# A change to a kernel

A Trainium2 kernel in Tile. Each change is traced through the code before it is run; then its result is given, and at the end why.

## The inputs

From the reference program:

~~~python
D_MODEL = 2048
BATCH = 1
SEQ = 512
DEPTH = 1
N_MIXERS = 2
GRID_W = 64
NA_HEADS = 16
NA_HEAD_DIM = D_MODEL // NA_HEADS
WIN_H = 8
WIN_W = 16
ML_PROJ_FACTOR = 2
ML_INNER = ML_PROJ_FACTOR * D_MODEL
ML_HEADS = 4
ML_HEAD_DIM = ML_INNER // ML_HEADS
ML_QKV_BLOCK = 4
ML_CONV_K = 4
ML_CHUNK = 64
MLP_HIDDEN = 4 * D_MODEL
RMS_EPS = 1e-6
LN_EPS = 1e-5
kernel_name = 'hybrid_natten_mlstm_encoder'
_drawn_inputs = setup_inputs
def setup_inputs(seed: int = 0) -> dict:
    key = jax.random.key(seed)
    ks = iter(jax.random.split(key, 32))
    nrm = lambda shape, s: jax.random.normal(next(ks), shape, jnp.float32) * s
    n_a = (DEPTH + N_MIXERS - 1) // N_MIXERS
    n_m = DEPTH // N_MIXERS
    D, I, NH = D_MODEL, ML_INNER, ML_HEADS
    f_bias = jnp.tile(jnp.linspace(3.0, 6.0, NH, dtype=jnp.float32), 2)
    return {
        'x': nrm((BATCH, SEQ, D), 1.0),
        'norm_mix': 1.0 + nrm((DEPTH, D), 0.02),
        'norm_mlp': 1.0 + nrm((DEPTH, D), 0.02),
        'na_w_qkv': nrm((n_a, D, 3 * D), D ** -0.5),
        'na_q_gain': 1.0 + nrm((n_a, NA_HEAD_DIM), 0.02),
        'na_k_gain': 1.0 + nrm((n_a, NA_HEAD_DIM), 0.02),
        'na_rel_bias': nrm((n_a, NA_HEADS, 2 * WIN_H - 1, 2 * WIN_W - 1), 0.1),
        'na_w_o': nrm((n_a, D, D), D ** -0.5),
        'ml_w_up': nrm((n_m, D, 2 * I), D ** -0.5),
        'ml_conv_w': nrm((n_m, ML_CONV_K, I), ML_CONV_K ** -0.5),
        'ml_conv_b': nrm((n_m, I), 0.02),
        'ml_w_q': nrm((n_m, I // ML_QKV_BLOCK, ML_QKV_BLOCK, ML_QKV_BLOCK), ML_QKV_BLOCK ** -0.5),
        'ml_w_k': nrm((n_m, I // ML_QKV_BLOCK, ML_QKV_BLOCK, ML_QKV_BLOCK), ML_QKV_BLOCK ** -0.5),
        'ml_w_v': nrm((n_m, I // ML_QKV_BLOCK, ML_QKV_BLOCK, ML_QKV_BLOCK), ML_QKV_BLOCK ** -0.5),
        'ml_w_ig': nrm((n_m, 3 * I, 2 * NH), (3 * I) ** -0.5),
        'ml_b_ig': nrm((n_m, 2 * NH), 0.1),
        'ml_w_fg': nrm((n_m, 3 * I, 2 * NH), (3 * I) ** -0.5),
        'ml_b_fg': f_bias[None, :] + nrm((n_m, 2 * NH), 0.1),
        'ml_out_norm': 1.0 + nrm((n_m, I), 0.02),
        'ml_skip': 1.0 + nrm((n_m, I), 0.02),
        'ml_w_down': nrm((n_m, I, D), I ** -0.5),
        'mlp_w1': nrm((DEPTH, D, MLP_HIDDEN), D ** -0.5),
        'mlp_w2': nrm((DEPTH, MLP_HIDDEN, D), MLP_HIDDEN ** -0.5),
    }
def setup_inputs(seed=0):
    import zlib
    import numpy as np
    out = dict(_drawn_inputs(seed))
    spreads = {}
    factors = {'norm_mix': 8.0,
     'norm_mlp': 8.889,
     'na_q_gain': 8.0,
     'na_k_gain': 8.0,
     'na_rel_bias': 3.809}
    for name, (base, spread) in spreads.items():
        noise = np.random.default_rng([zlib.crc32(name.encode()), seed]).standard_normal(out[name].shape)
        drawn = base * np.exp(spread * noise) if base else spread * noise
        out[name] = __import__('jax').numpy.asarray(drawn.astype(out[name].dtype))
    for name, factor in factors.items():
        out[name] = (out[name] * factor).astype(out[name].dtype)
    return out
~~~

## The kernel

This version passes the check below. Lines that stand in the diff are not repeated here, as marked.

~~~python
from contextlib import ExitStack
import numpy as np
import concourse.bass as bass
import concourse.tile as tile
from concourse import mybir
from concourse.masks import make_identity
from concourse._compat import with_exitstack
F32 = mybir.dt.float32
F32R = mybir.dt.float32r
AF = mybir.ActivationFunctionType
ALU = mybir.AluOpType
AX = mybir.AxisListType
P = 128
T = 512
D = 2048
KT = D // P
ROWS, COLS = 8, 64
HEADS = 16
WIN_W = 16
# ... lines 20 to 47 stand in the diff
    res = ctx.enter_context(tc.tile_pool(name="res", bufs=KT))
# ... lines 49 to 63 stand in the diff
    ones_r = {}
    for n in (P, D):
        tmp = ttile(f"ones_{n}")
        nc.vector.memset(tmp[:, :P], 1.0 / n)
        ones_r[n] = const.tile([P, P], F32R, name=f"ones_r_{n}")
# ... lines 69 to 102 stand in the diff
        side.append((pos[0] + lag, fn))
    def run_side(until):
        while True:
            due = sorted((s for s in side if s[0] <= until), key=lambda s: s[0])
            if not due:
                return
            for s in due:
# ... lines 110 to 408 stand in the diff
    }
    nc = bacc.Bacc("TRN2", target_bir_lowering=False, num_devices=1)
    arrays, args = {}, []
    for name, v in ins.items():
# ... lines 413 to 420 stand in the diff
~~~

## The check

Each version is built for the chip and then run in the instruction-level simulator with its race detector on. The run must end, and the outputs must be finite and agree with the reference within bounds. A version can fail by a data race, a semaphore race, a deadlock, NaN or inf, wrong values, a read of memory that it has not written, or a refusal by the build. The simulator fills memory that was never written with NaN and refuses most reads of bytes that still belong to an earlier tile. Tile gives a tile its slot at its first write; tiles of one tag take their slots in the order in which the code first writes them, while other ready work may be reordered; a deadlock over slots is found when the kernel is built. The race detector takes semaphore waits and drains, with what follows from them, as order. Queue order serves between TensorE's matmuls and transposes, except in the row-tile case below; on another engine it does not order a compute instruction's write after an earlier compute instruction's read, whatever the distance. It also counts as data races, when nothing orders them, two engines on one PSUM bank and 32-partition quadrant, reads included; two matmuls from different row tiles of one tiling mode into one bank and quadrant; and two Pool instructions in which different Q7 cores both read or both write the same 16 partitions, the cores being counted from each operand's start partition. A wait on an engine's compute instruction covers its earlier compute instructions. Most reads of SBUF or PSUM bytes last written under another tensor's name are refused, padding included.

## Change 1, to the kernel above

~~~diff
--- before.py
+++ after.py
@@ -20,28 +20,21 @@
 HID = 8192
 NCH = HID // D
 QB = 4
-CPB = COLS // QB
-NPC = 4
-KTP = KT // NPC
-BW = 48 * ROWS
+NG = D // T
 EPS = 1e-6
 SCALE = float(P) ** -0.5
 NEG = -3.0e38
-def window_masks():
-    def mask(block, first, width):
-        m = np.full((P, width * ROWS), NEG, np.float32)
-        for cl in range(CPB):
-            c0 = min(max(block * CPB + cl - WIN_W // 2, 0), COLS - WIN_W) - first
-            m[cl * ROWS:(cl + 1) * ROWS, c0 * ROWS:(c0 + WIN_W) * ROWS] = 0.0
-        return m
-    return np.concatenate([mask(0, 0, 32), mask(3, 32, 32)], axis=1), mask(1, 0, 48)
+KEYS = ((0, 3), (0, 1), (1, 2), (2, 3))
+REACH = ((0, 1), (1, 2), (2, 3), (3, 0))
+SPAN = ((0, 192, 64), (64, 320, 0), (192, 448, 0), (320, 512, 0))
 class Unit:
-    def __init__(self, name, src, act, done, early=False):
-        self.name, self.src, self.act, self.done, self.early = name, src, act, done, early
-        self.raw, self.parts, self.ps, self.piece = {}, {}, None, None
+    def __init__(self, name, src, act, done, kind):
+        self.name, self.src, self.act, self.done, self.kind = name, src, act, done, kind
+        self.n = KT // 4 if kind == "narrow" else KT
+        self.raw, self.parts, self.ps = {}, {}, None
+        self.load, self.before, self.after = None, None, None
 @with_exitstack
-def natten_mlp_kernel(ctx, tc, x, norm_mix, norm_mlp, w_qkv, q_gain, k_gain, bias, mask_ends, mask_inner,
-                      w_o, w1, w2, out):
+def natten_mlp_kernel(ctx, tc, x_t, gains, w_qkv, bias, w_o, w1, w2, out_t):
     nc = tc.nc
     const = ctx.enter_context(tc.tile_pool(name="const", bufs=1))
     act = ctx.enter_context(tc.tile_pool(name="act", bufs=KT))
@@ -49,15 +42,32 @@
     work = ctx.enter_context(tc.tile_pool(name="work", bufs=32))
     raw = ctx.enter_context(tc.tile_pool(name="raw", bufs=5))
     hl = ctx.enter_context(tc.tile_pool(name="hl", bufs=4))
-    small = ctx.enter_context(tc.tile_pool(name="small", bufs=4))
-    pmm = ctx.enter_context(tc.tile_pool(name="pmm", bufs=3, space=bass.MemoryType.PSUM))
-    pat = ctx.enter_context(tc.tile_pool(name="pat", bufs=5, space=bass.MemoryType.PSUM))
+    small = ctx.enter_context(tc.tile_pool(name="small", bufs=8))
+    psum = ctx.enter_context(tc.tile_pool(name="psum", bufs=8, space=bass.MemoryType.PSUM))
     def wtile(name, dt=F32):
         return work.tile([P, T], dt, tag="w", name=name)
     def bank(name):
-        return pat.tile([P, T], F32, tag="b", name=name)
+        return psum.tile([P, T], F32, tag="b", name=name)
     def ttile(name):
-        return small.tile([P, T], F32, tag="t", name=name, bufs=1)
+        return small.tile([P, T], F32, tag="t", name=name, bufs=2)
+    def pair(in_act, name):
+        if in_act:
+            return (act.tile([P, T], F32R, tag="h", name=f"{name}h"), act.tile([P, T], F32R, tag="l", name=f"{name}l"))
+        return wtile(f"{name}h", F32R), wtile(f"{name}l", F32R)
+    def split(src, name, in_act=False, gain=None):
+        h, l = pair(in_act, name)
+        if gain is None:
+            nc.scalar.activation(h, src, AF.Copy)
+            nc.vector.tensor_tensor(out=l, in0=src, in1=h.bitcast(F32), op=ALU.subtract)
+        else:
+            nc.scalar.activation(h, src, AF.Copy, scale=gain)
+            nc.vector.scalar_tensor_tensor(out=l, in0=src, scalar=gain, in1=h.bitcast(F32),
+                                           op0=ALU.mult, op1=ALU.subtract)
+        return h, l
+    gain = const.tile([P, 2 * KT + 2], F32, name="gain")
+    nc.scalar.dma_start(out=gain, in_=gains)
+    g_mix, g_mlp = gain[:, :KT], gain[:, KT:2 * KT]
+    g_q, g_k = gain[:, 2 * KT:2 * KT + 1], gain[:, 2 * KT + 1:]
     nc.scalar.preload_act_table_set("natural_log_exp_and_others")
     ident = const.tile([P, P], F32, name="ident")
     make_identity(nc, ident)
@@ -69,34 +79,6 @@
         nc.vector.tensor_copy(out=ones_r[n], in_=tmp[:, :P])
     eps = const.tile([P, 1], F32, name="eps")
     nc.vector.memset(eps, EPS)
-    g_mix = const.tile([P, KT], F32, name="g_mix")
-    g_mlp = const.tile([P, KT], F32, name="g_mlp")
-    g_q = const.tile([P, 1], F32, name="g_q")
-    g_k = const.tile([P, 1], F32, name="g_k")
-    for dst, src in ((g_mix, norm_mix), (g_q, q_gain), (g_k, k_gain), (g_mlp, norm_mlp)):
-        nc.gpsimd.dma_start(out=dst, in_=src.rearrange("(k p) -> p k", p=P))
-    x_v = x.rearrange("(r j c) d -> j c r d", r=ROWS, j=QB)
-    out_v = out.rearrange("(r j c) d -> j c r d", r=ROWS, j=QB)
-    def transposed(srcs, name):
-        ps = bank(name)
-        for j, s in enumerate(srcs):
-            nc.tensor.transpose(out=ps[:, j * P:(j + 1) * P], in_=s, identity=ident)
-        return ps
-    def pair(in_act, name):
-        if in_act:
-            return (act.tile([P, T], F32R, tag="h", name=f"{name}h"), act.tile([P, T], F32R, tag="l", name=f"{name}l"))
-        return wtile(f"{name}h", F32R), wtile(f"{name}l", F32R)
-    def split(src, name, in_act=False):
-        h, l = pair(in_act, name)
-        nc.scalar.activation(h, src, AF.Copy)
-        nc.vector.tensor_tensor(out=l, in0=src, in1=h.bitcast(F32), op=ALU.subtract)
-        return h, l
-    def split_gain(src, gain, name, in_act=False):
-        h, l = pair(in_act, name)
-        nc.scalar.activation(h, src, AF.Copy, scale=gain)
-        nc.vector.scalar_tensor_tensor(out=l, in0=src, scalar=gain, in1=h.bitcast(F32),
-                                       op0=ALU.mult, op1=ALU.subtract)
-        return h, l
     side = []
     pos = [0]
     def later(lag, fn):
@@ -110,299 +92,298 @@
                 side.remove(s)
                 s[1]()
     def load_raw(u, i):
-        if u.early:
-            t = work.tile([P, KTP, P], F32, tag="w", name=f"w_{u.name}_{i}")
-            nc.sync.dma_start(out=t, in_=u.src[i * KTP * P:(i + 1) * KTP * P].rearrange("(k p) n -> p k n", p=P))
-            u.raw[i] = t
-        elif i % 2 == 0:
-            t = raw.tile([P, 2 * KTP, P], F32, tag="raw", name=f"w_{u.name}_{i}")
-            nc.sync.dma_start(out=t, in_=u.src[i * KTP * P:(i + 2) * KTP * P].rearrange("(k p) n -> p k n", p=P))
-            u.raw[i], u.raw[i + 1] = t[:, :KTP], t[:, KTP:]
+        if i % 2:
+            return
+        t = raw.tile([P, 2, T], F32, tag="raw", name=f"w_{u.name}_{i}")
+        if u.load is not None and i == 0:
+            for m in range(2):
+                u.load(m)
+                nc.sync.dma_start(out=t[:, m], in_=u.src[m * P:(m + 1) * P])
+        elif u.kind != "narrow":
+            nc.sync.dma_start(out=t, in_=u.src[i * P:(i + 2) * P].rearrange("(k p) n -> p k n", p=P))
+        else:
+            nc.sync.dma_start(out=t.rearrange("p a (k n) -> p (a k) n", n=P),
+                              in_=u.src[i * T:(i + 2) * T].rearrange("(k p) n -> p k n", p=P))
+        if u.load is not None and i:
+            u.load(i)
+            u.load(i + 1)
+        u.raw[i], u.raw[i + 1] = t[:, 0], t[:, 1]
     def split_raw(u, i):
-        h = hl.tile([P, KTP, P], F32R, tag="wh", name=f"wh_{u.name}_{i}")
-        l = hl.tile([P, KTP, P], F32R, tag="wl", name=f"wl_{u.name}_{i}")
+        h = hl.tile([P, T], F32R, tag="wh", name=f"wh_{u.name}_{i}")
+        l = hl.tile([P, T], F32R, tag="wl", name=f"wl_{u.name}_{i}")
         s = u.raw.pop(i)
         nc.scalar.activation(h, s, AF.Copy)
         nc.vector.tensor_tensor(out=l, in0=s, in1=h.bitcast(F32), op=ALU.subtract)
         u.parts[i] = (h, l)
     def multiply(u, i):
         if u.ps is None:
-            u.ps = pmm.tile([P, T], F32, tag="mm", name=f"mm_{u.name}")
-        h, l = u.parts.pop(i)
-        for kk in range(KTP):
-            k = i * KTP + kk
+            u.ps = [bank(f"mm_{u.name}_{j}") for j in range(1 if u.kind == "narrow" else 4)]
+        wh, wl = u.parts.pop(i)
+        for n in range(4):
+            c = slice(n * P, (n + 1) * P)
+            k, ps = (4 * i + n, u.ps[0]) if u.kind == "narrow" else (i, u.ps[n])
             ah, al = u.act[k]
-            nc.tensor.matmul(out=u.ps, lhsT=h[:, kk, :], rhs=ah, start=(k == 0), stop=False)
-            nc.tensor.matmul(out=u.ps, lhsT=h[:, kk, :], rhs=al, start=False, stop=False)
-            nc.tensor.matmul(out=u.ps, lhsT=l[:, kk, :], rhs=ah, start=False, stop=(k == KT - 1))
+            if u.kind == "tokens":
+                ops = ((ah[:, c], wh), (ah[:, c], wl), (al[:, c], wh))
+            else:
+                ops = ((wh[:, c], ah), (wh[:, c], al), (wl[:, c], ah))
+            for m, (a, b) in enumerate(ops):
+                nc.tensor.matmul(out=ps, lhsT=a, rhs=b, start=(k == 0 and m == 0), stop=(k == KT - 1 and m == 2))
     def run(chunks):
-        AHEAD, LOAD = 3, 10
+        AHEAD, LOAD = 3, 9
         loaded = prepared = 0
-        for n, (u, i, before) in enumerate(chunks):
-            if before is not None:
-                before()
+        for n, (u, i) in enumerate(chunks):
             while loaded < min(n + LOAD + 1, len(chunks)):
-                load_raw(*chunks[loaded][:2])
+                load_raw(*chunks[loaded])
                 loaded += 1
+            if u.before is not None:
+                u.before(i)
             while prepared < min(n + AHEAD + 1, len(chunks)):
-                split_raw(*chunks[prepared][:2])
+                split_raw(*chunks[prepared])
                 prepared += 1
             multiply(u, i)
             pos[0] += 1
-            if u.piece is not None:
-                u.piece(i)
-            if i == NPC - 1 and u.early:
-                later(0, lambda u=u: u.done(u.ps))
-            elif i == NPC - 1:
+            if u.after is not None:
+                u.after(i)
+            if i == u.n - 1:
                 u.done(u.ps)
             run_side(pos[0])
-    def rsqrt_mean(sq, n, name, r, then, lag=2, in_act=False):
-        sh, sl = split(sq, f"sq_{name}", in_act)
-        def sums():
+    rstd = const.tile([P, T], F32, name="rstd")
+    def inverse_rms(sq, n, name, then, lag=2, in_act=False):
+        sh, sl = split(sq, f"{name}s", in_act)
+        def finish():
             ms = bank(f"ms_{name}")
             nc.tensor.matmul(out=ms, lhsT=ones_r[n], rhs=sh, start=True, stop=False)
             nc.tensor.matmul(out=ms, lhsT=ones_r[n], rhs=sl, start=False, stop=True)
-            y = act.tile([P, T], F32, tag="h", name=f"y_{name}") if in_act else wtile(f"y_{name}")
+            if in_act:
+                y, r = (act.tile([P, T], F32, tag=t, name=f"{name}{t}") for t in "hl")
+            else:
+                y, r = wtile(f"{name}y"), wtile(f"{name}n")
             nc.scalar.activation(y, ms, AF.Ln, bias=eps)
             nc.scalar.activation(y, y, AF.Exp, scale=-0.5)
             nc.vector.scalar_tensor_tensor(out=r, in0=y, scalar=-0.5, in1=y, op0=ALU.mult, op1=ALU.mult)
             nc.vector.scalar_tensor_tensor(out=r, in0=ms, scalar=eps, in1=r, op0=ALU.add, op1=ALU.mult)
             nc.vector.scalar_tensor_tensor(out=r, in0=r, scalar=1.5, in1=y, op0=ALU.add, op1=ALU.mult)
-            if then is not None:
-                then()
-        later(lag, sums)
-    xa = []
-    sqa = const.tile([P, T], F32, name="sqa")
-    rstd = const.tile([P, T], F32, tag="rstd", name="rstd")
-    def add_squares(k, src, sq):
-        nc.scalar.activation(sqa if k == 0 else sq, src, AF.Square)
+            then(y, r)
+        later(lag, finish)
+    xa, xt = [], {}
+    sq_sum = const.tile([P, T], F32, name="sq_sum")
+    r_mix = const.tile([P, QB], F32, name="r_mix")
+    def load_x(k):
+        xt[k] = wtile(f"x_{k}")
+        nc.sync.dma_start(out=xt[k], in_=x_t[k * P:(k + 1) * P])
+    def enter_x(k):
+        xa.append(split(xt[k], f"x{k}", in_act=True, gain=g_mix[:, k:k + 1]))
+    def add_square(k, total, src, sq):
+        nc.scalar.activation(sq if k else total, src, AF.Square)
         if k:
-            nc.gpsimd.tensor_tensor(out=sqa, in0=sqa, in1=sq, op=ALU.add)
-    xt = {}
-    def load_x(n):
+            nc.gpsimd.tensor_tensor(out=total, in0=total, in1=sq, op=ALU.add)
+    def keep_rstd(y, r):
+        nc.scalar.activation(rstd, r, AF.Copy)
+        ps = bank("r_mix")
         for j in range(QB):
-            xt[n, j] = wtile(f"x_{n}_{j}")
-            nc.scalar.dma_start(out=xt[n, j], in_=x_v[j, :, :, n * T:(n + 1) * T])
-    def enter_x(n):
-        def go():
-            for m in range(KTP):
-                k = n * KTP + m
-                ps = transposed([xt[n, j][:, m * P:(m + 1) * P] for j in range(QB)], f"xt_{k}")
-                xa.append(split_gain(ps, g_mix[:, k:k + 1], f"x{k}", in_act=True))
-                add_squares(k, ps, wtile(f"xsq_{k}") if k else None)
-            if n == 3:
-                rsqrt_mean(sqa, D, "x", rstd, None)
-        return go
-    masks = [wtile("mask_ends"), wtile("mask_inner")]
+            nc.tensor.transpose(out=ps[:, j * P:(j + 1) * P], in_=r[:, j * P:(j + 1) * P], identity=ident)
+        nc.vector.tensor_copy(out=r_mix, in_=ps[:, ::P])
+    oa = [None] * HEADS
+    heads_out = []
+    vs = {}
     bts = {}
+    def enter_heads(h0, h1):
+        for h in range(h0, h1):
+            oa[h] = split(heads_out[h], f"oa_{h}", in_act=True)
     def load_bias(h):
         if h < HEADS:
             bts[h] = wtile(f"bt_{h}")
-            nc.gpsimd.dma_start(out=bts[h][:, :BW], in_=bias[h])
-    oa = [None] * HEADS
+            nc.sync.dma_start(out=bts[h], in_=bias[h])
+    def v_done(g):
+        def done(ps):
+            vs[g] = [split(ps[j], f"v{g}_{j}", gain=r_mix[:, j:j + 1]) for j in range(QB)]
+        return done
     class Head:
         def __init__(self, h):
             self.h = h
-        def qk_done(self, which, gain):
+            self.p = {}
+        def normed(self, which, gain, then=None):
             def done(ps):
                 name = f"{which}{self.h}"
                 q = wtile(f"{name}r")
-                nc.vector.tensor_tensor(out=q, in0=ps, in1=rstd, op=ALU.mult)
+                nc.vector.tensor_tensor(out=q, in0=ps[0], in1=rstd, op=ALU.mult)
                 sq = wtile(f"{name}s")
                 nc.scalar.activation(sq, q, AF.Square)
-                r = wtile(f"{name}n")
-                def then():
-                    nc.vector.scalar_tensor_tensor(out=r, in0=q, scalar=gain, in1=r, op0=ALU.mult, op1=ALU.mult)
-                    setattr(self, which, split(r, name))
-                rsqrt_mean(sq, P, name, r, then)
+                def norm(y, r):
+                    cut = 64 if which == "q" else 0
+                    for dst, src in ((slice(cut, T), slice(0, T - cut)), (slice(0, cut), slice(T - cut, T))):
+                        if src.start < T:
+                            nc.vector.scalar_tensor_tensor(out=y[:, dst], in0=q[:, src], scalar=gain, in1=r[:, src],
+                                                           op0=ALU.mult, op1=ALU.mult)
+                    setattr(self, which, split(y, name))
+                inverse_rms(sq, P, name, norm)
+                if then is not None:
+                    then()
             return done
-        def v_done(self, ps):
+        def attend(self):
+            load_bias(self.h + 1)
+            later(3, lambda: self.scores(0))
+            later(4, lambda: self.scores(1))
+            later(6, self.transposed)
+            later(8, self.mix)
+        def scores(self, n):
             h = self.h
-            self.vt = wtile(f"vt_{h}")
-            nc.vector.tensor_tensor(out=self.vt, in0=ps, in1=rstd, op=ALU.mult)
-            self.bm = [wtile(f"bm_{h}_{i}") for i in range(2)]
-            bt = bts.pop(h)
-            me, mi = masks
-            nc.vector.tensor_tensor(out=self.bm[0][:, :256], in0=me[:, :256], in1=bt[:, 128:384], op=ALU.add)
-            nc.vector.tensor_tensor(out=self.bm[0][:, 256:], in0=me[:, 256:], in1=bt[:, 0:256], op=ALU.add)
-            nc.vector.tensor_tensor(out=self.bm[1][:, :BW], in0=mi[:, :BW], in1=bt[:, :BW], op=ALU.add)
-            load_bias(h + 1)
-            self.p = {}
-            later(1, self.values)
-            later(1, lambda: self.scores(0, ((0, 0, 256, 0), (3, 256, 256, 256))))
-            later(2, lambda: self.scores(1, ((1, 0, 384, 0),)))
-            later(3, lambda: self.scores(2, ((2, 128, 384, 0),)))
-            later(6, self.probabilities)
-            later(8, self.mix)
-        def values(self):
-            pv = transposed([self.vt[:, j * P:(j + 1) * P] for j in range(QB)], f"pv_{self.h}")
-            self.v = split(pv, f"v{self.h}")
-        def scores(self, n, blocks):
-            h, width = self.h, sum(w for _, _, w, _ in blocks)
             s = bank(f"s_{h}_{n}")
-            for b, k0, w, o in blocks:
-                q, k = ([z[:, b * P:(b + 1) * P] for z in self.q], [z[:, k0:k0 + w] for z in self.k])
-                nc.tensor.matmul(out=s[:, o:o + w], lhsT=q[0], rhs=k[0], start=True, stop=False)
-                nc.tensor.matmul(out=s[:, o:o + w], lhsT=q[0], rhs=k[1], start=False, stop=False)
-                nc.tensor.matmul(out=s[:, o:o + w], lhsT=q[1], rhs=k[0], start=False, stop=True)
-            m = len(blocks)
+            for i in range(2):
+                b = 2 * n + i
+                q = [z[:, b * P:(b + 1) * P] for z in self.q]
+                if b == 0:
+                    k = [z.rearrange("p (n m) -> p n m", m=P)[:, 0::3, :] for z in self.k]
+                else:
+                    k = [z[:, (b - 1) * P:(b + 1) * P] for z in self.k]
+                o = s[:, i * 256:(i + 1) * 256]
+                nc.tensor.matmul(out=o, lhsT=q[0], rhs=k[0], start=True, stop=False)
+                nc.tensor.matmul(out=o, lhsT=q[0], rhs=k[1], start=False, stop=False)
+                nc.tensor.matmul(out=o, lhsT=q[1], rhs=k[0], start=False, stop=True)
             t = wtile(f"t_{h}_{n}")
-            nc.vector.scalar_tensor_tensor(out=t[:, :width], in0=s[:, :width], scalar=SCALE,
-                                           in1=self.bm[min(n, 1)][:, :width], op0=ALU.mult, op1=ALU.add)
-            st = small.tile([P, 6], F32, tag="st", name=f"st_{h}_{n}", bufs=8)
-            nc.vector.tensor_reduce(out=st[:, 0:m], in_=t[:, :width].rearrange("p (b k) -> p b k", b=m),
-                                    axis=AX.X, op=ALU.max, negate=True)
-            for i, (_, _, w, o) in enumerate(blocks):
-                nc.scalar.activation(t[:, o:o + w], t[:, o:o + w], AF.Exp, bias=st[:, i:i + 1],
-                                     accum_out=st[:, 2 + i:3 + i])
-            nc.vector.reciprocal(out=st[:, 4:4 + m], in_=st[:, 2:2 + m])
-            for i, (b, _, w, o) in enumerate(blocks):
-                nc.vector.tensor_scalar(out=t[:, o:o + w], in0=t[:, o:o + w], scalar1=st[:, 4 + i:5 + i],
-                                        scalar2=None, op0=ALU.mult)
-                self.p[b] = t[:, o:o + w]
-        def probabilities(self):
+            halves = [t[:, i * 256:(i + 1) * 256] for i in range(2)]
+            if n == 0:
+                nc.vector.scalar_tensor_tensor(out=t, in0=s, scalar=SCALE, in1=bts[h], op0=ALU.mult, op1=ALU.add)
+            else:
+                bt = bts.pop(h)
+                for i in range(2):
+                    nc.vector.scalar_tensor_tensor(out=halves[i], in0=s[:, i * 256:(i + 1) * 256], scalar=SCALE,
+                                                   in1=bt[:, 256:], op0=ALU.mult, op1=ALU.add)
+            st = small.tile([P, 6], F32, tag="st", name=f"st_{h}_{n}")
+            nc.vector.tensor_reduce(out=st[:, 0:2], in_=t.rearrange("p (b k) -> p b k", b=2), axis=AX.X, op=ALU.max,
+                                    negate=True)
+            for i in range(2):
+                nc.scalar.activation(halves[i], halves[i], AF.Exp, bias=st[:, i:i + 1], accum_out=st[:, 2 + i:3 + i])
+            nc.vector.reciprocal(out=st[:, 4:6], in_=st[:, 2:4])
+            for i in range(2):
+                nc.vector.tensor_scalar(out=halves[i], in0=halves[i], scalar1=st[:, 4 + i:5 + i], scalar2=None,
+                                        op0=ALU.mult)
+                self.p[2 * n + i] = halves[i]
+        def transposed(self):
             h, p = self.h, self.p
-            tiles = ((1, (0, 1, 2)), (2, (1, 2, 3)), (0, (0, 1)), (3, (2, 3)))
-            first = (0, 0, 1, 2)
             self.pt = []
-            ps = None
-            for n, blocks in tiles:
-                if n != 3:
-                    ps, o = bank(f"pt_{h}_{n}"), 0
-                o0 = o
-                for b in blocks:
-                    k = (n - first[b]) * P
-                    nc.tensor.transpose(out=ps[:, o:o + P], in_=p[b][:, k:k + P], identity=ident)
-                    o += P
-                self.pt.append((n, blocks[0] * P, o0, o))
-                if n != 0:
-                    ph = wtile(f"ph_{h}_{n}", F32R)
-                    pl = wtile(f"pl_{h}_{n}", F32R)
-                    nc.scalar.activation(ph[:, :o], ps[:, :o], AF.Copy)
-                    nc.vector.tensor_tensor(out=pl[:, :o], in0=ps[:, :o], in1=ph[:, :o].bitcast(F32), op=ALU.subtract)
-                    if n == 3:
-                        self.pt[2] += (ph, pl)
-                    self.pt[-1] += (ph, pl)
+            for n in range(2):
+                ps = bank(f"pt_{h}_{n}")
+                for i in range(2):
+                    tile_ = 2 * n + i
+                    for m, b in enumerate(REACH[tile_]):
+                        key = KEYS[b].index(tile_) * P
+                        nc.tensor.transpose(out=ps[:, (2 * i + m) * P:(2 * i + m + 1) * P], in_=p[b][:, key:key + P],
+                                            identity=ident)
+                ph, pl = split(ps, f"p{h}_{n}")
+                self.pt += [(ph[:, :256], pl[:, :256]), (ph[:, 256:], pl[:, 256:])]
         def mix(self):
             h = self.h
             o = bank(f"o_{h}")
-            vh, vl = self.v
-            for i, (n, q0, o0, o1, ph, pl) in enumerate(self.pt):
-                dst = o[:, q0:q0 + o1 - o0]
-                vs = slice(n * P, (n + 1) * P)
-                last = i == len(self.pt) - 1
-                nc.tensor.matmul(out=dst, lhsT=vh[:, vs], rhs=ph[:, o0:o1], start=(i == 0), stop=False, skip_group_check=True)
-                nc.tensor.matmul(out=dst, lhsT=vh[:, vs], rhs=pl[:, o0:o1], start=False, stop=False, skip_group_check=True)
-                nc.tensor.matmul(out=dst, lhsT=vl[:, vs], rhs=ph[:, o0:o1], start=False, stop=last, skip_group_check=True)
+            c = slice((h % 4) * P, (h % 4 + 1) * P)
+            for n, (ph, pl) in enumerate(self.pt):
+                vh, vl = (z[:, c] for z in vs[h // 4][n])
+                q0, q1, off = SPAN[n]
+                ph, pl, dst = ph[:, off:off + q1 - q0], pl[:, off:off + q1 - q0], o[:, q0:q1]
+                for m, (a, b) in enumerate(((vh, ph), (vh, pl), (vl, ph))):
+                    nc.tensor.matmul(out=dst, lhsT=a, rhs=b, start=(n + m == 0), stop=(n == 3 and m == 2),
+                                     skip_group_check=True)
             r = res.tile([P, T], F32, tag="r", name=f"at_{h}")
             nc.scalar.activation(r, o, AF.Copy)
             heads_out.append(r)
             if h == HEADS - 1:
                 enter_heads(h, HEADS)
-    heads_out = []
-    def enter_heads(h0, h1):
-        for h in range(h0, h1):
-            oa[h] = split(heads_out[h], f"oa_{h}", in_act=True)
-    head_units = []
-    for h in range(HEADS):
-        hd = Head(h)
-        early = h == 0
-        head_units.append([
-            Unit(f"q{h}", w_qkv[:, h * P:(h + 1) * P], xa, hd.qk_done("q", g_q), early),
-            Unit(f"k{h}", w_qkv[:, D + h * P:D + (h + 1) * P], xa, hd.qk_done("k", g_k), early),
-            Unit(f"v{h}", w_qkv[:, 2 * D + h * P:2 * D + (h + 1) * P], xa, hd.v_done, early),
-        ])
-    head_units[-1][2].piece = lambda i: enter_heads(i * KTP, min((i + 1) * KTP, HEADS - 1))
-    xb, acc, xr = [], [], {}
-    def o_done(f):
+    units = []
+    for g in range(NG):
+        u = Unit(f"v{g}", w_qkv[:, 2 * D + g * T:2 * D + (g + 1) * T], xa, v_done(g), "tokens")
+        units.append(u)
+        for h in range(4 * g, 4 * g + 4):
+            hd = Head(h)
+            units.append(Unit(f"q{h}", w_qkv[:, h * P:(h + 1) * P], xa, hd.normed("q", g_q), "narrow"))
+            units.append(Unit(f"k{h}", w_qkv[:, D + h * P:D + (h + 1) * P], xa, hd.normed("k", g_k, hd.attend), "narrow"))
+    def enter_ahead(i):
+        for k in ((0, 1) if i == 0 else (i + 1,) if i + 1 < KT else ()):
+            enter_x(k)
+        if i == KT // 2:
+            load_bias(0)
+    def squares(i):
+        add_square(i, sq_sum, xt[i], xt[i])
+        if i == KT - 1:
+            inverse_rms(sq_sum, D, "x", keep_rstd, lag=1)
+    units[0].after = squares
+    units[0].load = load_x
+    units[0].before = enter_ahead
+    units[-1].after = lambda i: later(1, lambda: enter_heads(4 * i, min(4 * i + 4, HEADS - 1)))
+    acc, xb = [], []
+    def load_residual(g):
+        def before(i):
+            if i == 0:
+                for f in range(4 * g, 4 * g + 4):
+                    acc.append(res.tile([P, T], F32, tag="r", name=f"acc_{f}"))
+                    nc.sync.dma_start(out=acc[f], in_=x_t[f * P:(f + 1) * P])
+        return before
+    def o_done(g):
         def done(ps):
-            px = transposed([xr[f][:, j * P:(j + 1) * P] for j in range(QB)], f"px_{f}")
-            t = ttile(f"xt_{f}")
-            nc.scalar.activation(t, px, AF.Copy)
-            a = res.tile([P, T], F32, tag="r", name=f"acc_{f}")
-            nc.vector.tensor_tensor(out=a, in0=ps, in1=t, op=ALU.add)
-            xb.append(split_gain(a, g_mlp[:, f:f + 1], f"a{f}"))
-            add_squares(f, a, ttile(f"asq_{f}") if f else None)
-            acc.append(a)
-            if f == KT - 1:
-                rsqrt_mean(sqa, D, "a", rstd2, None, lag=3, in_act=True)
+            for f in range(4 * g, 4 * g + 4):
+                nc.vector.tensor_tensor(out=acc[f], in0=ps[f % 4], in1=acc[f], op=ALU.add)
+                xb.append(split(acc[f], f"a{f}", gain=g_mlp[:, f:f + 1]))
+                add_square(f, sq_sum, acc[f], ttile(f"asq_{f}") if f else None)
+            if g == NG - 1:
+                inverse_rms(sq_sum, D, "a", keep_rstd2, lag=3, in_act=True)
         return done
-    rstd2 = rstd
-    def load_xr(f):
-        def go():
-            xr[f] = raw.tile([P, T], F32, tag="xr", name=f"xr_{f}", bufs=1)
-            for j in range(QB):
-                nc.sync.dma_start(out=xr[f][:, j * P:(j + 1) * P], in_=x_v[j, :, :, f * P:(f + 1) * P])
-        return go
-    o_units = [Unit(f"o{f}", w_o[:, f * P:(f + 1) * P], oa, o_done(f)) for f in range(KT)]
+    def keep_rstd2(y, r):
+        nc.scalar.activation(rstd, r, AF.Copy)
+    for g in range(NG):
+        u = Unit(f"o{g}", w_o[:, g * T:(g + 1) * T], oa, o_done(g), "wide")
+        u.before = load_residual(g)
+        units.append(u)
     ha = {}
-    def h_done(c, n):
+    def h_done(c):
         def done(ps):
-            z = ttile(f"z_{c}_{n}")
-            nc.vector.scalar_tensor_tensor(out=z, in0=ps, scalar=0.0, in1=rstd2, op0=ALU.max, op1=ALU.mult)
-            nc.scalar.activation(z, z, AF.Square)
-            ha[c].append(split(z, f"ha_{c}_{n}", in_act=True))
+            for s in ps:
+                z = ttile(f"z_{c}_{len(ha[c])}")
+                nc.vector.scalar_tensor_tensor(out=z, in0=s, scalar=0.0, in1=rstd, op0=ALU.max, op1=ALU.mult)
+                nc.scalar.activation(z, z, AF.Square)
+                ha[c].append(split(z, f"ha_{c}_{len(ha[c])}", in_act=True))
         return done
-    def y_done(c, f):
+    def y_done(c, f0):
         def done(ps):
-            nc.vector.tensor_tensor(out=acc[f], in0=acc[f], in1=ps, op=ALU.add)
-            if c < NCH - 1:
-                return
-            py = transposed([acc[f][:, j * P:(j + 1) * P] for j in range(QB)], f"py_{f}")
-            y = ttile(f"y_{f}")
-            nc.scalar.activation(y, py, AF.Copy)
-            for j in range(QB):
-                nc.scalar.dma_start(out=out_v[j, :, :, f * P:(f + 1) * P], in_=y[:, j * P:(j + 1) * P])
+            for f, s in enumerate(ps, f0):
+                nc.vector.tensor_tensor(out=acc[f], in0=acc[f], in1=s, op=ALU.add)
+                if c == NCH - 1:
+                    nc.sync.dma_start(out=out_t[f * P:(f + 1) * P], in_=acc[f])
         return done
-    mlp_units = []
     for c in range(NCH):
         ha[c] = []
-        for n in range(KT):
-            col = (c * KT + n) * P
-            mlp_units.append(Unit(f"h{c}_{n}", w1[:, col:col + P], xb, h_done(c, n)))
-        for f in range(KT):
-            mlp_units.append(Unit(f"y{c}_{f}", w2[c * D:(c + 1) * D, f * P:(f + 1) * P], ha[c], y_done(c, f)))
-    for n in range(4):
-        load_x(n)
-    chunks = []
-    for i in range(NPC):
-        for n, u in enumerate(head_units[0]):
-            before = enter_x(0) if i + n == 0 else enter_x(i + 1) if n == 1 and i < NPC - 1 else None
-            chunks.append((u, i, before))
-    for us in head_units[1:]:
-        chunks += [(u, i, None) for u in us for i in range(NPC)]
-    chunks += [(u, i, None) for u in o_units[:3] for i in range(NPC - 1)]
-    for f, u in enumerate(o_units):
-        chunks += [(u, i, load_xr(f) if i == NPC - 1 else None) for i in range(NPC - 1 if f < 3 else 0, NPC)]
-    chunks += [(u, i, None) for u in mlp_units for i in range(NPC)]
-    nc.gpsimd.dma_start(out=masks[0], in_=mask_ends)
-    nc.gpsimd.dma_start(out=masks[1][:, :BW], in_=mask_inner)
-    load_bias(0)
-    run(chunks)
+        for g in range(NG):
+            col = c * D + g * T
+            units.append(Unit(f"h{c}_{g}", w1[:, col:col + T], xb, h_done(c), "wide"))
+        rows = slice(c * D, (c + 1) * D)
+        for g in range(NG):
+            if c == NCH - 1 and g == NG - 1:
+                for f in range(4 * g, 4 * g + 4):
+                    units.append(Unit(f"y{c}_{g}_{f}", w2[rows, f * P:(f + 1) * P], ha[c], y_done(c, f), "narrow"))
+            else:
+                units.append(Unit(f"y{c}_{g}", w2[rows, g * T:(g + 1) * T], ha[c], y_done(c, 4 * g), "wide"))
+    run([(u, i) for u in units for i in range(u.n)])
     run_side(1 << 30)
 def kernel(**inputs):
     import concourse.bacc as bacc
     from concourse.bass_utils import run_bass_kernel_spmd
     a = {k: np.asarray(v) for k, v in inputs.items()}
     rb = a["na_rel_bias"][0]
-    wide = np.zeros((HEADS, rb.shape[1], 63), np.float32)
-    wide[:, :, 16:47] = rb
-    cl = np.arange(CPB)[:, None, None, None]
-    r = np.arange(ROWS)[None, :, None, None]
-    u = np.arange(48)[None, None, :, None]
-    i = np.arange(ROWS)[None, None, None, :]
-    bias = wide[:, i - r + 7 + 0 * u + 0 * cl, u - cl + 15 + 0 * r + 0 * i].reshape(HEADS, P, BW)
-    mask_ends, mask_inner = window_masks()
+    bias = np.full((HEADS, P, 2 * 2 * P), NEG, np.float32)
+    r = np.arange(ROWS)[:, None, None]
+    i = np.arange(ROWS)[None, None, :]
+    u = np.arange(WIN_W)[None, :, None]
+    for cl in range(WIN_W):
+        rows = slice(cl * ROWS, (cl + 1) * ROWS)
+        first, off = (u - cl + 7, P) if cl < 8 else (u - (cl - 8) + 15, 0)
+        bias[:, rows, off:off + P] = rb[:, i - r + 7 + 0 * u, first + 0 * (i + r)].reshape(HEADS, ROWS, P)
+        off = 2 * P + cl * ROWS
+        bias[:, rows, off:off + P] = rb[:, i - r + 7 + 0 * u, u + 7 + 0 * (i + r)].reshape(HEADS, ROWS, P)
     ins = {
-        "x": a["x"].reshape(T, D),
-        "norm_mix": a["norm_mix"].reshape(D),
-        "norm_mlp": a["norm_mlp"].reshape(D),
+        "x_t": a["x"].reshape(ROWS, COLS, D).transpose(2, 1, 0).reshape(D, T),
+        "gains": np.concatenate([a["norm_mix"].reshape(KT, P), a["norm_mlp"].reshape(KT, P),
+                                 a["na_q_gain"].reshape(1, P), a["na_k_gain"].reshape(1, P)]).T,
         "w_qkv": a["na_w_qkv"][0],
-        "q_gain": a["na_q_gain"].reshape(P),
-        "k_gain": a["na_k_gain"].reshape(P),
         "bias": bias,
-        "mask_ends": mask_ends,
-        "mask_inner": mask_inner,
         "w_o": a["na_w_o"][0],
         "w1": a["mlp_w1"][0],
         "w2": a["mlp_w2"][0],
@@ -413,8 +394,9 @@
         v = np.ascontiguousarray(v)
         arrays[f"in_{name}"] = v
         args.append(nc.dram_tensor(f"in_{name}", v.shape, mybir.dt.from_np(v.dtype), kind="ExternalInput").ap())
-    out = nc.dram_tensor("out_0", (T, D), F32, kind="ExternalOutput").ap()
+    out = nc.dram_tensor("out_0", (D, T), F32, kind="ExternalOutput").ap()
     with tile.TileContext(nc) as tc:
         natten_mlp_kernel(tc, *args, out)
     res = run_bass_kernel_spmd(nc, [arrays], core_ids=[0])
-    return res.results[0]["out_0"].reshape(a["x"].shape)
+    y = res.results[0]["out_0"].reshape(D, COLS, ROWS).transpose(2, 1, 0)
+    return np.ascontiguousarray(y).reshape(a["x"].shape)
~~~

### Trace

1. Hunks in order.
- Constants: `CPB`, `NPC`, `KTP`, `BW` go and `NG = 4`, `KEYS`, `REACH`, `SPAN` arrive. `Unit` gains `kind`, `n`, `load`, `before`, `after`.
- Pools: `small` bufs 8 (tag `t` 2), and one PSUM pool of 8 banks, tag `b`, replaces 3 + 5.
- `split` takes a gain. One `gain` tile [128, 34] is loaded on the scalar queue. The four gain DMAs and the x views go.
- `load_raw`, `split_raw`, `multiply`, `run`: raw tiles are [P, 2, T], and a unit holds one bank (narrow) or four (tokens, wide).
- `inverse_rms` replaces `rsqrt_mean`. `sq_sum`, `rstd`, `r_mix` are const tiles, and `keep_rstd` writes the last two.
- `v_done` splits V with `r_mix` as gain. Q is rotated by 64 columns. Scores, transposes and mix are rebuilt.
- Residual loads go into `acc`, and MLP units become wide. The output is [D, T], and the host code rearranges x, bias and gains.

2. SBUF sum, per partition. act 32 x 2048 = 65536; res 16 x 2048 = 32768; work 32 x 2048 = 65536; raw 5 x 4096 = 20480; hl 8 x 2048 = 16384; small 2 x 2048 + 8 x 32 = 4352. Const: gain 160, ident 512, ones 1024, eps 32, rstd 2048, sq_sum 2048, r_mix 32, which is 5856. The total is 210912 against about 208 KiB, so it fits with about 1,900 bytes left. The Trainium skill's SBUF page gives about 208 KiB as usable after the descriptor scratch.

3. Does x arrive before use? At n = 0 the loop loads chunks 0 to 9. `load_raw(u, 0)` calls `u.load(0)` and `u.load(1)`, and i = 2 calls 2 and 3, up to xt[9] at i = 8. Then `u.before(0)` enters xa[0] and xa[1], and each later i enters i + 1. `multiply(u, i)` reads `u.act[i]`, already present. For i = 7, xa[8] was loaded at n = 0. For i = 15 nothing more enters, and xa has 16 pairs. This part closes.

4. The squares: `squares(0)` writes `sq_sum` from xt[0]. Later ones square xt[i] in place, after `enter_x(i)` read it in code order, and add on Pool from SBUF only. Tile puts waits on these. At i = 15 it calls `inverse_rms(sq_sum, D, "x", keep_rstd, lag=1)`. The split of the sum is issued at once, but `finish` goes to `later(1, finish)`.

5. What is the order at the end of v0? For chunk 15 of unit v0, `multiply(u, 15)` runs and then `pos[0] += 1` makes pos 16. Next `u.after(15)` queues `finish` at 16 + 1 = 17. Then `if i == u.n - 1: u.done(u.ps)` holds, since u.n = KT = 16, so `v_done(0)` runs now. `run_side(16)` follows and its filter `s[0] <= until` rejects 17. `finish` runs only after chunk 16, the first chunk of q0.

6. What does `v_done(0)` read? `vs[g] = [split(ps[j], ..., gain=r_mix[:, j:j+1]) ...]` executes its body immediately and is not deferred. `split` with a gain issues `nc.scalar.activation(h, src, AF.Copy, scale=gain)` and a vector `scalar_tensor_tensor` with `scalar=gain`, and both read `r_mix`. Could an earlier line fill `r_mix`? It is made by `r_mix = const.tile([P, QB], F32, name="r_mix")`. Its only writer is `nc.vector.tensor_copy(out=r_mix, in_=ps[:, ::P])` in `keep_rstd`, reached only through `then(y, r)` in `finish`. No memset or DMA writes it. So four reads stand before the tile's first write, on every schedule: Tile builds dependencies from code order, so the later write is held behind these reads rather than the reverse.

7. Does the read at least hit harmless bytes? A tile gets its slot at its first write, and const memory that was never written holds NaN. Either the access finds no written bytes or it carries NaN into v0_0. Both are a read of memory that was not written.

8. `rstd` might share that fault. It is read by `normed` of q0, whose done runs at pos 20, while `keep_rstd` is issued at pos 17. That one is sound. Groups 1 to 3 of V read `r_mix` long after 17, so only g = 0 is affected.

9. Remaining places: PSUM. v0 holds 4 banks, and ms_x and r_mix take two more. v1 to v3 hold 4 beside head work of at most a few banks that drain without waiting on v. o0 holds 4 beside head 15's ms, score, pt and o banks, which drain by themselves. No cycle appears.

10. Act slots: `enter_heads(4i, ...)` follows k15 chunk i, whose matmuls are the last reads of xa[4i] to xa[4i+3]. With k14 done at pos p, head 14 mixes at p + 8 and `enter_heads(12, 15)` comes at p + 9. Head 15 mixes at p + 16, and oa[15] is multiplied first at p + 23. Work holds `xb` as 16 pairs = 32 slots, with all head tiles released by then. The sum for "a" goes into act.

11. Geometry: query block 0 after rotation holds columns 448 to 511 and then 0 to 63. `k[:, 0::3, :]` gives key tiles 0 and 3, matching `KEYS[0] = (0, 3)`. Blocks 1 to 3 use tiles b-1 and b. For key tile 0, `REACH` (0, 1) places queries -64 to 191, and `SPAN` (0, 192, 64) drops the first 64. Tile 3 uses (3, 0): queries 320 to 447, then 448 to 511 from the first half of block 0. In `mix` the first matmul alone has start and clears the whole bank's bits, so the overlapping spans add where bits are set and overwrite elsewhere, as the Trainium skill's PSUM page states. This closes.

12. Weighing: the only fault found is the read of `r_mix` by `v_done(0)` at pos 16, before its sole write at pos 17. It is fixed by Python order and certain on every schedule, and it is met before any head is computed. NaN would be its consequence, so the unwritten read ranks first. The forecast is a failure by a read of unwritten memory.

Verdict before the run: it reads memory that it has not written, or goes out of bounds (chance of passing: 4 in 100).

### Result

The version read memory that it had not written, or went out of bounds.

~~~text
RuntimeError: Attempt to read data for sbuf tensor r_mix_99 (id: 15) accessed memory that's uninitialized
~~~

## Trying a fix

Steps 5 and 6 found this fault: `r_mix_99` is the const tile `r_mix`, read at pos 16 before its writer queued for 17. A repair must issue V's split after `keep_rstd`; deferring it by one chunk keeps the matmul order and needs no other scale.

~~~diff
--- before.py
+++ after.py
@@ -198,5 +198,7 @@
     def v_done(g):
         def done(ps):
-            vs[g] = [split(ps[j], f"v{g}_{j}", gain=r_mix[:, j:j + 1]) for j in range(QB)]
+            def scale():
+                vs[g] = [split(ps[j], f"v{g}_{j}", gain=r_mix[:, j:j + 1]) for j in range(QB)]
+            later(1, scale)
         return done
     class Head:
~~~

Both entries fall due at 17, and the stable sort keeps `finish`, queued first by `u.after`, ahead of `scale`, so `r_mix` is written first. The four v0 banks live one chunk longer, beside one for q0, ms_x and r_mix: 7 of 8. No head mixes before V is split. A fault in later head or MLP code, hidden until now, remains the main risk. Chance of passing: 85 in 100.

The patched version passed the check.

The pass confirms that V's scale is now written before it is read, so the patch cures the fault; it was not run on a chip. It sits in `v_done`, so it also defers groups 1 to 3 by one chunk, which their order did not need: a `g == 0` condition would have been enough. V's four banks are held that chunk longer, giving up some early PSUM release.

## Why change 1 failed

Tile takes its dependencies from code order, so no wait can put a write ahead of a read that was issued before it. That unwritten memory may as a rule not be read comes from the check and the message.

Before the change, `enter_x(3)` ran at pos 7 and `rsqrt_mean`, with its lag of 2, fell due at 9. The first done of an early unit was queued by `later(0, ...)` at 10, and V's at 12. `rstd` was therefore written before any done read it.

A chip would be harmed (not run): it would scale group 0 of V by leftover SBUF bytes, as the code order settles.

The trace in hindsight. Steps 5 and 6 reached the cause. Step 6's "four reads stand before the tile's first write" is false: four columns, each read by `nc.scalar.activation` and `nc.vector.scalar_tensor_tensor`, make eight. Step 3's "xa[8] was loaded at n = 0" is false: xt[8] was loaded then, and xa[8] is entered by `enter_ahead(7)`. Step 1's "MLP units become wide" is too broad: for `c == NCH - 1 and g == NG - 1` the code makes four "narrow" units. Step 2's 210912 bytes recount correctly. Step 9's "at most a few banks" is a guess, not a count. The message settles step 7's either-or: the checker refused the read as uninitialized. The pass of the patched version, which keeps that code apart from the later release of V's banks, settles for the simulator the space, bank, slot and geometry doubts of steps 2 and 9 to 11.

To carry over. When a change makes a completion callback read a tile that a deferred callback writes, compare both positions in the queue, including what runs immediately within the same trip, and require the write to be issued first.
